# A change to a kernel

A Trainium2 kernel in Tile. Each change is traced through the code before it is run; then its result is given, and at the end why.

## The inputs

From the reference program:

~~~python
D_MODEL = 1024
BATCH = 1
SEQ = 2048
DEPTH = 1
DEC_BATCH = 1
DEC_SEQ = 32
PAST_LEN = 1024
CHUNK = 64
BAND_CHUNKS = 8
WINDOW_A = BAND_CHUNKS * CHUNK
H_A = 8
HD_A = 64
MAX_REL = 128
H_B = 4
DK_B = 64
DV_B = 128
GK_RANK = 16
GK_NORM = 16.0
GLA_BLOCK = 16
D_FF = 2816
CONV_W = 3
EPS = 1e-6
NEG_INF = -1e30
W_A = H_A * HD_A
W_BK = H_B * DK_B
W_BV = H_B * DV_B
IN_SIZES = (W_A, W_A, W_A, W_BK, W_BK, W_BV, W_BV, GK_RANK, D_MODEL, D_MODEL)
D_IN = 3 * W_A + 2 * W_BK + 2 * W_BV + GK_RANK + 2 * D_MODEL
kernel_name = 'hybrid_chunkband_gla_convffn_step'
_drawn_inputs = setup_inputs
def setup_inputs(seed: int = 0) -> dict:
    key = jax.random.key(seed)
    ks = jax.random.split(key, 26)
    kv_rows = min(WINDOW_A, PAST_LEN)
    def nrm(k, shape, scale):
        return jax.random.normal(k, shape, jnp.float32) * scale
    return {
        'x_prompt': nrm(ks[0], (BATCH, SEQ, D_MODEL), 1.0),
        'x_sample': nrm(ks[1], (DEC_BATCH, DEC_SEQ, D_MODEL), 1.0),
        'cache_k_a': nrm(ks[2], (DEPTH, DEC_BATCH, kv_rows, H_A, HD_A), 1.0),
        'cache_v_a': nrm(ks[3], (DEPTH, DEC_BATCH, kv_rows, H_A, HD_A), 1.0),
        'state_gla': nrm(ks[4], (DEPTH, DEC_BATCH, H_B, DK_B, DV_B), 1.0),
        'state_conv': nrm(ks[5], (DEPTH, DEC_BATCH, CONV_W - 1, 2 * D_FF), 1.0),
        'c_prompt': nrm(ks[6], (BATCH, D_MODEL), 1.0),
        'c_sample': nrm(ks[7], (DEC_BATCH, D_MODEL), 1.0),
        'w_ada': nrm(ks[8], (DEPTH, D_MODEL, 6 * D_MODEL), 0.5 * D_MODEL ** -0.5),
        'b_ada': nrm(ks[9], (DEPTH, 6 * D_MODEL), 0.01),
        'g_pre_mix': 1.0 + nrm(ks[10], (DEPTH, D_MODEL), 0.05),
        'g_post_mix': 1.0 + nrm(ks[11], (DEPTH, D_MODEL), 0.05),
        'g_pre_ffn': 1.0 + nrm(ks[12], (DEPTH, D_MODEL), 0.05),
        'g_post_ffn': 1.0 + nrm(ks[13], (DEPTH, D_MODEL), 0.05),
        'w_in': nrm(ks[14], (DEPTH, D_MODEL, D_IN), D_MODEL ** -0.5),
        'w_gk2': nrm(ks[15], (DEPTH, GK_RANK, W_BK), GK_RANK ** -0.5),
        'b_gk': nrm(ks[16], (DEPTH, W_BK), 0.1),
        'rel_bias': nrm(ks[17], (DEPTH, H_A, 2 * MAX_REL + 1), 0.5),
        'g_gla': 1.0 + nrm(ks[18], (DEPTH, DV_B), 0.05),
        'w_br_a': nrm(ks[19], (DEPTH, W_A, D_MODEL), W_A ** -0.5),
        'w_br_b': nrm(ks[20], (DEPTH, W_BV, D_MODEL), W_BV ** -0.5),
        'w_out': nrm(ks[21], (DEPTH, D_MODEL, D_MODEL), D_MODEL ** -0.5),
        'w_up': nrm(ks[22], (DEPTH, D_MODEL, 2 * D_FF), D_MODEL ** -0.5),
        'w_dw': nrm(ks[23], (DEPTH, CONV_W, 2 * D_FF), CONV_W ** -0.5),
        'b_dw': nrm(ks[24], (DEPTH, 2 * D_FF), 0.01),
        'w_down': nrm(ks[25], (DEPTH, D_FF, D_MODEL), D_FF ** -0.5),
    }
def setup_inputs(seed=0):
    import zlib
    import numpy as np
    out = dict(_drawn_inputs(seed))
    spreads = {}
    factors = {'g_post_mix': 4.072, 'g_post_ffn': 3.934, 'rel_bias': 3.326, 'g_gla': 3.955, 'b_dw': 8.0}
    for name, (base, spread) in spreads.items():
        noise = np.random.default_rng([zlib.crc32(name.encode()), seed]).standard_normal(out[name].shape)
        drawn = base * np.exp(spread * noise) if base else spread * noise
        out[name] = __import__('jax').numpy.asarray(drawn.astype(out[name].dtype))
    for name, factor in factors.items():
        out[name] = (out[name] * factor).astype(out[name].dtype)
    return out
~~~

## The kernel

This version passes the check below. Parts that the changes do not touch are left out, as marked.

~~~python
from contextlib import ExitStack
import numpy as np
import concourse.bass as bass
import concourse.tile as tile
from concourse import mybir
from concourse.masks import make_identity
from concourse._compat import with_exitstack
F32 = mybir.dt.float32
F32R = mybir.dt.float32r
U8 = mybir.dt.uint8
AF = mybir.ActivationFunctionType
OP = mybir.AluOpType
AX = mybir.AxisListType
PSUM = bass.MemoryType.PSUM
DRAM = bass.MemoryType.DRAM
D = 1024
KD = 8
TP, TS = 2048, 32
T = TP + TS
NT = 17
HA, HD = 8, 64
FF = 2816
MF = 22
EPS = 1e-6
NEG = -1e30
NCOL = 1552
NB = 416
ND = 260
WIN = 5136
def rows_of(t):
    return 128 if t < 16 else TS
def dap(ap, offset, dims):
    return bass.AP(tensor=ap.tensor, offset=ap.offset + offset, ap=dims)
def f32(ap):
    return ap.bitcast(F32)
def parts(c0, n):
    out = []
    if c0 < TP:
        out.append((0, min(n, TP - c0), 0))
    if c0 + n > TP:
        out.append((max(0, TP - c0), n, 1))
    return out
@with_exitstack
def encoder_step(ctx: ExitStack, tc: tile.TileContext, I, O):
    nc = tc.nc
    def pool(st, name, bufs=1, **kw):
        return st.enter_context(tc.tile_pool(name=name, bufs=bufs, reuse_waits="tile", **kw))
    def split(hi, lo, src, keep=False):
        i = nc.scalar.activation(hi, src, AF.Copy)
        if keep:
            tc.keep_in_program_order(i)
        nc.vector.tensor_sub(lo, src, f32(hi))
    def mm3(out, terms, first=True, last=True):
        n = len(terms)
        for i, (ah, al, bh, bl) in enumerate(terms):
            nc.tensor.matmul(out, ah, bh, start=first and i == 0, stop=False)
            nc.tensor.matmul(out, ah, bl, start=False, stop=False)
            nc.tensor.matmul(out, al, bh, start=False, stop=last and i == n - 1)
    ctx.enter_context(tc.manual_schedule(engines={mybir.EngineType.PE}))
    consts = pool(ctx, "consts")
    dram = ctx.enter_context(tc.tile_pool(name="dram", bufs=1, space=DRAM))
    ident = consts.tile([128, 128], F32, name="ident")
    make_identity(nc, ident)
    eps = consts.tile([128, 1], F32, name="eps")
    nc.vector.memset(eps, EPS)
    onef = consts.tile([128, 128], F32, name="onef")
    nc.vector.memset(onef, 1.0)
    ones = consts.tile([128, 128], F32R, name="ones")
    nc.vector.tensor_copy(ones, onef)
    mod = consts.tile([128, 6, KD, 2], F32, name="mod")
    bada = consts.tile([128, 6, KD], F32, name="bada")
    gch = consts.tile([128, 4, KD], F32, name="gch")
    sc = consts.tile([128, KD, 2], F32, name="sc")
    ct = consts.tile([128, KD, 2], F32, name="ct")
    nc.sync.dma_start(ct, I["cT"])
    nc.sync.dma_start(bada, I["b_ada"])
    nc.sync.dma_start(gch, I["g_ch"])
    nc.scalar.activation(sc, ct, AF.Sigmoid)
    nc.vector.tensor_mul(sc, sc, ct)
    def ln_exp_table():
        tc.keep_in_program_order(nc.scalar.preload_act_table_set("natural_log_exp_and_others"))
    qs = dram.tile([HA, 128, T], F32, name="qs")
    ks = dram.tile([HA, 128, T], F32, name="ks")
    qbT = dram.tile([256, T], F32, name="qbT")
    kbT = dram.tile([256, T], F32, name="kbT")
    sgT = dram.tile([2048, T], F32, name="sgT")
    vn = dram.tile([T, NCOL], F32, name="vn")
    nbD = dram.tile([HA, 128, 256], F32, name="nbD")
    modD = dram.tile([2, 4 * D], F32, name="modD")
    yaT = dram.tile([512, T], F32, name="yaT")
    ybT = dram.tile([512, T], F32, name="ybT")
# ... lines 92 to 97 stand in the diff
        nc.vector.tensor_add(m, src, bada[:, v, ks_].unsqueeze(2).to_broadcast([128, n, 2]))
        g = {1: 0, 2: 1, 4: 2, 5: 3}.get(v)
        if g is not None:
            gg = gch[:, g, ks_].unsqueeze(2).to_broadcast([128, n, 2])
            nc.vector.scalar_tensor_tensor(m, m, 1.0 if v in (1, 4) else 0.0, gg, op0=OP.add, op1=OP.mult)
    def rstd_bcast(pl, pps, tag, s, n, w, bufs=1):
        sh = pl.tile([128, w], F32R, name="sh", tag="sh")
        sl = pl.tile([128, w], F32R, name="sl", tag="sl")
        split(sh[:, :n], sl[:, :n], s)
        def finish():
            p = pps.tile([128, 512], F32, name="pst", tag=tag)
            nc.tensor.matmul(p[:, :n], ones, sh[:, :n], start=True, stop=False)
            nc.tensor.matmul(p[:, :n], ones, sl[:, :n], start=False, stop=True)
            r0 = pl.tile([128, w], F32, name="rst0", tag="sh")
            t = pl.tile([128, w], F32, name="rstt", tag="sl")
            r = pl.tile([128, w], F32, name="rstd", tag="rstd", bufs=bufs)
            nc.scalar.activation(r0[:, :n], p[:, :n], AF.Ln, bias=eps, scale=1.0 / D)
            nc.scalar.activation(r0[:, :n], r0[:, :n], AF.Exp, scale=-0.5)
            nc.vector.scalar_tensor_tensor(t[:, :n], p[:, :n], D * EPS, r0[:, :n], op0=OP.add, op1=OP.mult)
            nc.vector.scalar_tensor_tensor(t[:, :n], t[:, :n], -0.5 / D, r0[:, :n], op0=OP.mult, op1=OP.mult)
            nc.vector.scalar_tensor_tensor(r[:, :n], t[:, :n], 1.5, r0[:, :n], op0=OP.add, op1=OP.mult)
            return r[:, :n]
        return finish
    w_in = I["w_in"]
    TA = 4 * NB
    arena = pool(ctx, "arena")
    hA = [arena.tile([128, KD, TA], F32R, name=f"hA{x}") for x in range(2)]
    hB = []
    def h_at(x, k, c0, n):
        return hA[x][:, k, c0:c0 + n] if c0 < TA else hB[x][:, k, c0 - TA:c0 - TA + n]
    ar2 = ctx.enter_context(ExitStack())
    mix = ctx.enter_context(ExitStack())
    psm = pool(mix, "psm", bufs=2, space=PSUM)
    def w_pieces(wp, c0, n, w, kp, wr=2):
        hi = wp.tile([128, KD, w], F32R, name="wh", tag="wh")
        lo = wp.tile([128, KD, w], F32R, name="wl", tag="wl")
        def piece(kk):
            raw = wp.tile([128, kp, w], F32, name="wr", tag="wr", bufs=wr)
            nc.sync.dma_start(raw[:, :, :n], dap(w_in, kk * 128 * WIN + c0, [[WIN, 128], [128 * WIN, kp], [1, n]]))
            nc.scalar.activation(hi[:, kk:kk + kp, :n], raw[:, :, :n], AF.Copy)
            nc.vector.tensor_sub(lo[:, kk:kk + kp, :n], raw[:, :, :n], f32(hi[:, kk:kk + kp, :n]))
        return (hi, lo), [lambda kk=kk: piece(kk) for kk in range(0, KD, kp)]
    def load_w(wp, c0, n, w, kp, wr=2):
        hl_, steps = w_pieces(wp, c0, n, w, kp, wr)
        for f in steps:
            f()
        return hl_
    def t_evac(stg, kind, c, b, p):
        cols = slice(NB * b, NB * b + NB)
        if kind in "qk":
            qh = stg.tile([128, NB], F32R, name="qh", tag="qh")
            ql = stg.tile([128, NB], F32R, name="ql", tag="ql")
            if kind == "q":
                nc.scalar.activation(qh, p, AF.Copy, scale=0.125)
                nc.vector.scalar_tensor_tensor(ql, p, 0.125, f32(qh), op0=OP.mult, op1=OP.subtract)
            else:
                split(qh, ql, p)
            dst = qs if kind == "q" else ks
            for x, r0, q_ in ((qh, 0, nc.scalar), (ql, 64, nc.sync)):
# ... lines 157 to 166 left out
        if kind == "g":
            nc.scalar.activation(x, p, AF.Tanh, scale=0.5)
            dst = sgT
        elif kind == "Q":
            nc.scalar.activation(x, p, AF.Copy, scale=0.125)
            dst = qbT
        else:
            nc.vector.tensor_copy(x, p)
            dst = kbT
# ... lines 176 to 178 left out
    NH = 208
    late_w = {}
    with ExitStack() as st:
# ... lines 182 to 195 left out
        XK = {}
        POOL = {2: (1, 3, 5, 7)}
        def prep_load(hb, q_=nc.sync):
# ... lines 199 to 203 left out
        def prep_stats(hb, add):
            sq = pp.tile([128, 2, NH], F32, name="sq", tag="sq", bufs=2)
# ... lines 206 to 259 left out
        first = [("Q", 1536), ("K", 1792)]
        w0, steps = zip(*[w_pieces(wp, c0, 256, 272, 2, 2) for _, c0 in first])
# ... lines 262 to 266 left out
            return [psx.tile([128, 512], F32, name="px", tag="px") for _ in range(4)]
# ... lines 268 to 276 left out
        r0 = fin0()
# ... lines 278 to 329 left out
        f3 = fins.pop(3)()
# ... lines 331 to 392 left out
            acc = wa.tile([128, 2, 512], F32, name="acc", tag="acc")
# ... lines 394 to 443 left out
        def side():
            yield from bias_tables()
            for blk in range(4, 12):
                yield from mod_late(blk)
            yield
            yield from mod_turn()
        side_ = side()
        n_chunks = [(512, 2048), (768, 2304), (1024, 2560), (1280, 2816), (0, 1024), (256, 1280)]
        for x, (c0, w0_) in enumerate(n_chunks):
# ... lines 453 to 468 left out
        for x, (kind, c, c0) in enumerate(chunks):
# ... lines 470 to 483 left out
        for _ in range(n):
# ... lines 485 to 545 left out
            ah = gp.tile([128, 256], F32R, name="ah", tag="ah")
            al = gp.tile([128, 256], F32R, name="al", tag="al")
# ... lines 548 to 609 left out
            po = pO.tile([128, 4, 128], F32, name="po", tag="po")
# ... lines 611 to 660 left out
        def step(gen):
            if gen is not None:
                next(gen, None)
# ... lines 664 to 698 left out
    SEG = 348
    W = SEG + 2
    def area(a, at, k, n):
        return a[:, at:at + k * n].rearrange("p (k n) -> p k n", k=k)
    def gates_of(dp, b, m):
        sg = dp.tile([128, 2, ND], F32, name="sgd", tag="sgd", bufs=4)
        for x, (src, r0) in enumerate(((sgT, 128 * m), (mbT, 128 * m))):
# ... lines 706 to 716 left out
        return hi, lo, [gates_of(dp, b, m) for m in range(3)]
    with ExitStack() as st:
# ... lines 719 to 724 left out
        psY = pool(att_st, "psY", space=PSUM)
# ... lines 726 to 760 left out
                def values():
                    nc.scalar.activation(vs[:, :, 0, :], vr, AF.Copy)
                    nc.gpsimd.tensor_sub(vs[:, :, 1, :], vr, f32(vs[:, :, 0, :]))
# ... lines 764 to 857 left out
            py = psY.tile([128, 256], F32, name="py", tag="py")
# ... lines 859 to 876 left out
                    def values(kt_):
                        return Vg[kt_ // 4][1][:, kt_ % 4].rearrange("p a d -> p (a d)")
# ... lines 879 to 892 left out
            ya = at_.tile([64, 256], F32, name="ya", tag="ya", bufs=2)
# ... lines 894 to 901 left out
        fA, fB = [[x.rearrange("p k t -> p (k t)") for x in h] for h in (hA, hB)]
# ... lines 903 to 925 left out
        def raw_y(src, n, b):
            out = []
            for k, tag in ((0, "wh"), (2, "wl")):
                raw = wt.tile([128, KD, 128], F32R, name="ybr", tag=tag)
                raw = f32(raw.rearrange("p a b -> p (a b)")[:, :2 * n]).rearrange("p (k n) -> p k n", k=2)
# ... lines 931 to 943 left out
        def branch_b():
            was = iter([(k, half) for half in range(2) for k in range(4)])
            for b in range(5):
                cols = slice(NB * b, NB * b + NB)
                for m in range(KD):
                    ms = slice(128 * m, 128 * m + 128)
                    if b == 0 and m in (0, 2, 4):
                        load_wb(m // 2 + 1)
                    if b < 4 and m == 2:
                        raws = raw_y(ybT, NB, b + 1)
                    if b < 4 and m == 4:
                        split_y(yb_[b + 1], raws)
                    if b == 4 and m == 1:
                        raws = raw_y(yaT, ND, 0)
# ... lines 958 to 964 left out
                    wh, wl = [x[:, :, 128 * (m % 2):128 * (m % 2) + 128] for x in wb_[m // 2]]
                    for k in range(4):
                        mm3(p[:, :NB], [(wh[:, k], wl[:, k], yb_[b][0][:, k], yb_[b][1][:, k])],
                            first=k == 0, last=k == 3)
# ... lines 969 to 982 left out
        def ustep(u):
            if u is not None:
                next(u)
# ... lines 986 to 994 left out
        whole = (3 * left + sum(own)) / len(units)
        due = 0.0
        for x, (h, g) in enumerate(units):
# ... lines 998 to 1006 left out
            events.sort(key=lambda e: e[0])
            for _, gen in events:
                if gen is not None:
                    next(gen, None)
            for _ in cur:
                pass
        att_st.close()
        pX = pool(ctx, "mhl", side="right")
        mhl = pX.tile([128, 12 * W], F32R, name="mhl", tag="mhl")
        mh, ml = area(mhl, 0, KD, ND), area(mhl, KD * ND, KD, ND)
        fp0 = pool(ctx, "ff0", side="right")
        s1 = ctx.enter_context(ExitStack())
        dp = pool(s1, "dD1", side="right")
        loads = block_loads(dp, 0, ya_)
        pull(filler, 1 << 20)
    mix.close()
    psX = pool(ctx, "psX", bufs=2, space=PSUM)
    psY = pool(ctx, "psY", bufs=3, space=PSUM)
    psR = pool(ctx, "psR", space=PSUM)
    s3 = ctx.enter_context(ExitStack())
    d3 = pool(s3, "dD3")
    ln_exp_table()
    def last_weights():
        raws = []
        for k in range(4, KD):
            if k % 2 == 0:
                raw = d3.tile([128, KD, ND], F32, name="wq", tag="oD", bufs=2).rearrange("p k n -> p (k n)")
            raws.append(raw[:, D * (k % 2):D * (k % 2) + D])
            nc.sync.dma_start(raws[-1], I["w_out"][128 * k:128 * k + 128, :])
        for k in range(4, KD):
            for c in range(0, D, 256):
                split(wo_[0][k][:, c:c + 256], wo_[1][k][:, c:c + 256], raws[k - 4][:, c:c + 256])
                yield
    def merge(b, loads, step, each=lambda m: None):
        hi, lo, sgs = loads
        for m in range(KD):
            ms = slice(128 * m, 128 * m + 128)
            each(m)
# ... lines 1045 to 1051 stand in the diff
            nc.scalar.activation(mh[:, m], sg[:, 0], AF.Copy, scale=0.5)
            nc.vector.scalar_tensor_tensor(ml[:, m], sg[:, 0], 0.5, f32(mh[:, m]), op0=OP.mult, op1=OP.subtract)
            if m < KD - 2 and m % 2 == 0:
                step()
    def project(b, step):
        t0 = ND * b
        o = d3.tile([128, KD, ND], F32, name="oD", tag="oD", bufs=2)
        sa = d3.tile([128, ND], F32, name="sa", tag="sa")
        def mms(p, m, ks_):
            ms = slice(128 * m, 128 * m + 128)
            mm3(p[:, :ND], [(wo_[0][k][:, ms], wo_[1][k][:, ms], mh[:, k], ml[:, k]) for k in ks_],
                first=ks_[0] == 0, last=ks_[-1] == KD - 1)
        head = [psY.tile([128, 512], F32, name="po", tag="po") for _ in range(3)]
        for k in range(KD - 1):
            next(rest, None)
            for m, p in enumerate(head):
                mms(p, m, [k])
        for m in range(KD):
            if m < 3:
                p = head[m]
                mms(p, m, [KD - 1])
            else:
                p = psY.tile([128, 512], F32, name="po", tag="po")
                mms(p, m, range(KD))
            nc.scalar.copy(o[:, m], p[:, :ND])
            if m == 0:
                nc.scalar.activation(sa, p[:, :ND], AF.Square)
            else:
                sq = d3.tile([128, ND], F32, name="sqD", tag="sqD", bufs=2)
                nc.scalar.activation(sq, p[:, :ND], AF.Square)
                nc.vector.tensor_add(sa, sa, sq)
            step()
            if m >= 2:
                step()
        return norms(t0, o, rstd_bcast(d3, psR, "pr", sa, ND, ND))
    def norms(t0, o, fin):
        def load(m):
            xt = d3.tile([128, ND], F32, name="xD", tag="xD", bufs=3)
            nc.sync.dma_start(xt, I["xT"][128 * m:128 * m + 128, t0:t0 + ND])
            return xt
        xs = [load(m) for m in range(2)]
        yield
        yield
        r = fin()
        sa = d3.tile([128, ND], F32, name="sa2", tag="sa2")
        for m in range(KD):
            if m + 2 < KD:
                xs.append(load(m + 2))
            for a, e, s in parts(t0, ND):
                nc.vector.scalar_tensor_tensor(o[:, m, a:e], o[:, m, a:e], mod[:, 2, m, s:s + 1], r[:, a:e],
                                               op0=OP.mult, op1=OP.mult)
            nc.gpsimd.tensor_add(o[:, m], o[:, m], xs[m])
            if m == 0:
                nc.scalar.activation(sa, o[:, m], AF.Square)
            else:
                sq = d3.tile([128, ND], F32, name="sqD", tag="sqD", bufs=2)
                nc.scalar.activation(sq, o[:, m], AF.Square)
                nc.vector.tensor_add(sa, sa, sq)
            nc.sync.dma_start(x1T[128 * m:128 * m + 128, t0:t0 + ND], o[:, m])
            if m < KD - 1:
                yield
        fin = rstd_bcast(d3, psR, "pr", sa, ND, ND)
        yield
        yield
        yield
        yield
        r = fin()
        for m in range(KD):
            h2 = d3.tile([128, ND], F32, name="h2", tag="h2", bufs=2)
            mul = nc.gpsimd if m % 2 else nc.vector
            mul.tensor_mul(h2, o[:, m], r)
            for a, e, s in parts(t0, ND):
# ... lines 1124 to 1136 stand in the diff
            for _ in range(2):
                next(rest, None)
    for b in range(NBLK - 1):
        merge(b, loads, step, each)
        loads = block_loads(dp, b + 1)
# ... lines 1142 to 1374 stand in the diff
    t = np.arange(128)[None, :]
    inter = s <= t
    end = s > t
    def level(w):
        mid = t // (2 * w) * (2 * w) + w
        return np.where(t >= mid, (s >= mid) & (s <= t), (s > t) & (s < mid))
    mid = t // 32 * 32 + 15
    diag = np.where(t > mid, (s > mid) & (s <= t), 0.0) - np.where(t < mid, (s > t) & (s <= mid), 0.0)
    cmat = np.concatenate([x.astype(np.float32) for x in (inter, end, level(64), level(32), diag)], axis=1)
    cmask = ((s // 32 == t // 32) & (s <= t)).astype(np.float32)
    return cmat, cmask
_OUTS = {"yT": (1024, 2080), "k_aT": (512, 544), "v_a": (544, 512), "gla_prompt": (256, 128),
         "gla_sample": (256, 128), "conv": (128, 44, 4)}
def kernel(**inputs):
    import concourse.bacc as bacc
    from concourse.bass_utils import run_bass_kernel_spmd
    a = {k: np.asarray(v) for k, v in inputs.items()}
    h = {k: a[k][0] for k in ("w_ada", "w_in", "w_br_a", "w_br_b", "w_out", "w_up", "w_down", "g_gla")}
    h["xT"] = np.concatenate([a["x_prompt"][0], a["x_sample"][0]], 0).T
# ... lines 1394 to 1407 left out
    arrays, I, O = {}, {}, {}
    for k, v in h.items():
        v = np.ascontiguousarray(v)
        arrays[f"in_{k}_dram"] = v
        I[k] = nc.dram_tensor(f"in_{k}_dram", v.shape, mybir.dt.from_np(v.dtype), kind="ExternalInput").ap()
    for k, shape in _OUTS.items():
        O[k] = nc.dram_tensor(f"out_{k}_dram", shape, F32, kind="ExternalOutput").ap()
    with tile.TileContext(nc) as tc:
        encoder_step(tc, I, O)
    r = run_bass_kernel_spmd(nc, [arrays], core_ids=[0]).results[0]
    r = {k: r[f"out_{k}_dram"] for k in _OUTS}
    y = np.ascontiguousarray(r["yT"].T)
    k = np.ascontiguousarray(r["k_aT"].T).reshape(544, 8, 64)
    v = r["v_a"].reshape(544, 8, 64)
    conv = np.ascontiguousarray(r["conv"].transpose(2, 1, 0)).reshape(4, 5632)
    gla = [r[x].reshape(1, 1, 4, 64, 128) for x in ("gla_prompt", "gla_sample")]
    return (y[None, :2048], y[None, 2048:], k[None, None, :512], v[None, None, :512], gla[0], conv[None, None, :2],
            k[None, None, 512:], v[None, None, 512:], gla[1], conv[None, None, 2:])
~~~

## The check

Each version is built for the chip and then run in the instruction-level simulator with its race detector on. The run must end, and the outputs must be finite and agree with the reference within bounds. A version can fail by a data race, a semaphore race, a deadlock, NaN or inf, wrong values, a read of memory that it has not written, or a refusal by the build. The simulator fills memory that was never written with NaN and refuses most reads of bytes that still belong to an earlier tile. Tile gives a tile its slot at its first write; tiles of one tag take their slots in the order in which the code first writes them, while other ready work may be reordered; a deadlock over slots is found when the kernel is built.

## Change 1, to the kernel above

~~~diff
--- before.py
+++ after.py
@@ -92,6 +92,8 @@
     mbT = dram.tile([D, T], F32, name="mbT")
     x1T = dram.tile([D, T], F32, name="x1T")
     h2T = dram.tile([D, T], F32, name="h2T")
+    hT = dram.tile([3, 4, 512, 350], F32, name="hT")
+    actD = dram.tile([3, MF, 128, 2, 348], F32, name="actD")
     def mod_finish(v, k0, n, src):
         ks_ = slice(k0, k0 + n)
         m = mod[:, v, ks_, :]
@@ -1045,7 +1047,9 @@
             if m + 3 < KD:
                 sgs.append(gates_of(dp, b, m + 3))
             sg = sgs[m]
-            p = psX.tile([128, 512], F32, name="px", tag=f"x{m % 2}")
+            if m % 2 == 0:
+                ad = psX.tile([128, 2, 512], F32, name="ad", tag="ad")
+            p = ad[:, m % 2]
             mm3(p[:, :ND], [(wa_[0][k][:, ms], wa_[1][k][:, ms], hi[:, k], lo[:, k]) for k in range(4)])
             nc.vector.scalar_tensor_tensor(sg[:, 0], sg[:, 0], 1.0, p[:, :ND], op0=OP.add, op1=OP.mult)
             nc.gpsimd.tensor_add(sg[:, 0], sg[:, 0], sg[:, 1])
@@ -1124,13 +1128,56 @@
                 nc.scalar.activation(h2[:, a:e], h2[:, a:e], AF.Identity, bias=mod[:, 3, m, s:s + 1],
                                      scale=mod[:, 4, m, s:s + 1])
             nc.sync.dma_start(h2T[128 * m:128 * m + 128, t0:t0 + ND], h2)
+            if m == KD - 1:
+                ndone[0] += 1
             if m % 2:
                 yield
     NBLK = T // ND
     queue = []
+    ndone = [0]
+    lens = (SEG, SEG, SEG - 2, SEG - 2, SEG - 2, SEG - 2)
+    segs = [(sum(lens[:i]), n) for i, n in enumerate(lens)]
+    WP = (W, W - 2, W)
+    def load_h(raw, pieces, w):
+        for x, k, i in pieces:
+            t0 = segs[i][0]
+            rows = h2T[128 * k:128 * k + 128, :]
+            r = raw[:, x]
+            if i == 0:
+                nc.gpsimd.memset(r[:, 0:2], 0.0)
+                nc.sync.dma_start(r[:, 2:w], rows[:, 0:w - 2])
+            elif i < 5:
+                nc.sync.dma_start(r[:, 0:w], rows[:, t0 - 2:t0 - 2 + w])
+            else:
+                o = TP - t0 + 2
+                nc.sync.dma_start(r[:, 0:o], rows[:, t0 - 2:TP])
+                nc.gpsimd.memset(r[:, o:o + 2], 0.0)
+                nc.sync.dma_start(r[:, o + 2:o + 2 + TS], rows[:, TP:T])
+    def h_tile():
+        return fp0.tile([128, 2, W], F32, name="ht", tag="ht", bufs=3)
+    def sums(p):
+        w = WP[p]
+        for j in range(4):
+            x, y = h_tile(), h_tile()
+            load_h(x, [(0, j, 2 * p), (1, j, 2 * p + 1)], w)
+            load_h(y, [(0, 4 + j, 2 * p), (1, 4 + j, 2 * p + 1)], w)
+            yield
+            x0, x1, y0, y1 = x[:, 0, :w], x[:, 1, :w], y[:, 0, :w], y[:, 1, :w]
+            nc.gpsimd.tensor_sub(x0, x1, x0)
+            nc.gpsimd.tensor_sub(x1, y1, x1)
+            nc.gpsimd.tensor_sub(y1, y1, x0)
+            nc.gpsimd.tensor_sub(y0, y0, y1)
+            for i, v in ((0, x), (2, y)):
+                nc.sync.dma_start(dap(hT, ((4 * p + i) * 512 + 128 * j) * W, [[W, 128], [512 * W, 2], [1, w]]), v[:, :, :w])
+            yield
+    sumq = [(3, sums(0)), (6, sums(1)), (8, sums(2))]
+    def sum_step():
+        while sumq and ndone[0] >= sumq[0][0] and next(sumq[0][1], 1) == 1:
+            sumq.pop(0)
     def step():
         while queue and next(queue[0], 1) == 1:
             queue.pop(0)
+        sum_step()
     rest = last_weights()
     def each(m):
         if m >= 2:
@@ -1142,233 +1189,346 @@
         queue.append(project(b, step))
     merge(NBLK - 1, loads, step)
     s1.close()
-    lens = (SEG, SEG, SEG - 2, SEG - 2, SEG - 2, SEG - 2)
-    segs = [(sum(lens[:i]), n) for i, n in enumerate(lens)]
-    fp = pool(ctx, "ff", side="right")
+    ffst = ctx.enter_context(ExitStack())
+    fp = pool(ffst, "ff", side="right")
     cw = fp0.tile([128, 44, 4], F32, name="cw")
     stT = fp0.tile([128, 44, 2], F32, name="stT")
     uc = fp0.tile([128, 44, 4], F32, name="uc")
     nc.sync.dma_start(cw, I["conv_w"])
     nc.sync.dma_start(stT, I["conv_st"])
-    H2 = [[area(fA[1], KD * W * (2 * i + x), KD, W) for x in range(2)] for i in range(2)]
-    WU = [[[area(fA[0], c + 1024 * (2 * x + y), KD, 128) for y in range(2)] for x in range(2)] for c in (9216, 4096)]
-    WD = [[a[:, c + D * y:c + D * y + D] for y in range(2)]
-          for a, c in ((fA[0], 0), (fA[0], 2048), (fA[1], 4 * KD * W))]
-    ACT = [mhl[:, 2 * W * i:2 * W * i + 2 * W].rearrange("p (y w) -> p y w", y=2) for i in range(6)]
-    def load_seg(i):
-        t0, n = segs[i]
-        last = t0 + n == T
-        hi, lo = H2[i % 2]
-        w = 2 + n + (2 if last else 0)
+    OPS = ("B11", "T2", "T1", "B21", "T3", "B22", "T4")
+    HP = [[area(a, c + 4 * W * x, 4, W) for x in range(2)]
+          for a, c in [(fA[1], 8 * W * i) for i in range(4)] + [(fA[0], 8 * W * i) for i in range(4)]
+          + [(fB[0], 0), (fB[1], 0)]]
+    HB = {"B11": (0, 0), "B21": (4, 0), "B22": (4, 1)}
+    HT = {"T1": 0, "T3": 1, "T4": 2, "T2": 3}
+    HO = {}
+    def load_ops(todo):
+        raws = {}
+        def load(i):
+            p, x, j = todo[i]
+            w = WP[p]
+            raws[i] = raw = h_tile()
+            if x in HB:
+                k, s = HB[x]
+                load_h(raw, [(y, k + j + y, 2 * p + s) for y in range(2)], w)
+            else:
+                nc.sync.dma_start(raw[:, :, :w], dap(hT, ((4 * p + HT[x]) * 512 + 128 * j) * W,
+                                                     [[W, 128], [128 * W, 2], [1, w]]))
+        todo = [(p, x, j) for p, x in todo for j in (0, 2)]
+        load(0)
+        if len(todo) > 1:
+            load(1)
+        yield
+        for i, (p, x, j) in enumerate(todo):
+            if i + 2 < len(todo):
+                load(i + 2)
+            hi, lo = HO[p, x] = HP[(7 * p + OPS.index(x)) % 10]
+            w = WP[p]
+            split(hi[:, j:j + 2, :w], lo[:, j:j + 2, :w], raws.pop(i)[:, :, :w])
+            yield
+    RING = [(fA[0], 9216 + 1024 * i) for i in range(4)] + [(fB[1], 2048)] + [(fB[1], 1024 * i) for i in range(2)] \
+        + [(fB[0], 1024 * i) for i in range(3)] + [(fA[1], 11200 + 1024 * i) for i in range(2)]
+    nring = [0]
+    def ring():
+        a, c = RING[nring[0] % len(RING)]
+        nring[0] += 1
+        return [area(a, c + 512 * x, 4, 128) for x in range(2)]
+    f2 = None
+    ups = iter([(p, m) for p in range(3) for m in range(MF)])
+    RU, WO, srcs = [], {}, [fp]
+    def load_up():
+        for p, m in ups:
+            raws = []
+            src = srcs[-1]
+            srcs.insert(0, srcs.pop())
+            for x in range(2):
+                raw = src.tile([128, KD, 128], F32, name="wur", tag=f"wur{x}")
+                nc.sync.dma_start(raw, dap(I["w_up"], x * FF + 128 * m, [[2 * FF, 128], [128 * 2 * FF, KD], [1, 128]]))
+                raws.append(raw)
+            RU.append((p, m, raws))
+            break
+    def weights():
+        while RU:
+            p, m, (a, g) = RU.pop(0)
+            a11, a12, a21, a22 = a[:, 0:4], a[:, 4:8], g[:, 0:4], g[:, 4:8]
+            s = [fp.tile([128, 4, 128], F32, name=f"s{i}", tag=f"s{i}") for i in range(4)]
+            for x, y in (("A11", a11), ("S2", s[1]), ("S1", s[0]), ("A12", a12), ("S3", s[2]), ("S4", s[3]), ("A22", a22)):
+                if x == "A11":
+                    nc.gpsimd.tensor_add(s[0], a21, a22)
+                    nc.gpsimd.tensor_sub(s[1], s[0], a11)
+                elif x == "S1":
+                    nc.gpsimd.tensor_sub(s[2], a11, a21)
+                    nc.gpsimd.tensor_sub(s[3], a12, s[1])
+                hi, lo = WO[p, m, x] = ring()
+                nc.scalar.activation(hi, y, AF.Copy)
+                sub = nc.gpsimd if x == "A22" else nc.vector
+                sub.tensor_sub(lo, y, f32(hi))
+                if x == "A22":
+                    load_up()
+                yield
+    U3 = fp.tile([128, W], F32, name="u3")
+    def prod(out, p, m, x, y, first):
+        wh, wl = WO[p, m, x]
+        hi, lo = HO[p, y]
+        w = WP[p]
+        for k in range(4):
+            for i, (l_, r_) in enumerate(((wh, hi), (wh, lo), (wl, hi))):
+                nc.tensor.matmul(out[:, :w], l_[:, k], r_[:, k, :w], start=first and k == 0 and i == 0,
+                                 stop=k == 3 and i == 2, skip_group_check=True)
+    def conv_outputs(u, c):
+        o = TP - segs[5][0] + 2
+        nc.vector.tensor_copy(u[:, o:o + 2], stT[:, c, :])
+        nc.vector.tensor_copy(uc[:, c, 0:2], u[:, o - 2:o])
+        nc.vector.tensor_copy(uc[:, c, 2:4], u[:, o + TS:o + TS + 2])
+    def conv(y, u, c, o):
+        nc.scalar.activation(y[:, :, :o], u[:, :, 2:2 + o], AF.Identity, bias=cw[:, c, 3:4], scale=cw[:, c, 2:3])
+        for j in (1, 0):
+            nc.vector.scalar_tensor_tensor(y[:, :, :o], u[:, :, j:j + o], cw[:, c, j:j + 1], y[:, :, :o],
+                                           op0=OP.mult, op1=OP.add)
+    def g_half(p, m, b, p1, ya):
+        w = WP[p]
+        o = w - 2
+        prod(b, p, m, "A22", "T4", False)
+        nc.vector.tensor_add(CG[:, 0, :w], b[:, :w], p1[:, 0, :w])
+        conv(YG, CG, m + MF, o)
+        nc.vector.tensor_mul(ya[:, :, :o], ya[:, :, :o], YG[:, :, :o])
+        nc.sync.dma_start(actD[p, m, :, :, :o], ya[:, :, :o])
+    def up(p, m, prev, side):
+        w = WP[p]
+        o = w - 2
+        ad = psX.tile([128, 2, 512], F32, name="ad", tag="ad")
+        p1, ya = P1[m % 2], YA[m % 2]
+        prod(ad[:, 0], p, m, "A11", "B11", True)
+        nc.scalar.copy(p1[:, 0, :w], ad[:, 0, :w])
+        side()
+        if prev:
+            g_half(*prev)
+        side()
+        b = psY.tile([128, 512], F32, name="po", tag="po")
+        prod(b, p, m, "S2", "T2", True)
+        nc.vector.tensor_add(U2[:, 0, :w], b[:, :w], p1[:, 0, :w])
+        side()
+        prod(ad[:, 1], p, m, "S1", "T1", True)
+        nc.scalar.copy(P5[:, 0, :w], ad[:, 1, :w])
+        side()
+        prod(ad[:, 0], p, m, "A12", "B21", False)
+        side()
+        prod(b, p, m, "S3", "T3", False)
+        nc.vector.tensor_add(U3[:, :w], b[:, :w], p1[:, 0, :w])
+        nc.gpsimd.tensor_add(CG[:, 1, :w], U3[:, :w], P5[:, 0, :w])
+        if p == 2:
+            conv_outputs(CG[:, 1], m + MF)
+        side()
+        prod(ad[:, 1], p, m, "S4", "B22", False)
+        nc.vector.tensor_add(ad[:, 1, :w], ad[:, 1, :w], U2[:, 0, :w])
+        if p == 2:
+            conv_outputs(ad[:, 1], m)
+        conv(ya, ad, m, o)
+        nc.scalar.activation(ya[:, :, :o], ya[:, :, :o], AF.Gelu_apprx_tanh)
+        side()
+        return p, m, b, p1, ya
+    AP_ = [(fA[1], i) for i in range(3, 8)] + [(fA[0], i) for i in range(9)] + [(fB[0], 0), (fB[0], 1)] \
+        + [(fB[1], 0), (fB[1], 1)] + [(fA[1], i) for i in (0, 1, 2, 8)]
+    AO, WD = {}, {}
+    def load_acts(p):
+        o = WP[p] - 2
+        raws = {}
         def load(k):
-            raw = fp0.tile([128, W], F32, name="h2r", tag="h2r", bufs=4)
-            rows = h2T[128 * k:128 * k + 128, :]
-            if t0 == 0:
-                nc.gpsimd.memset(raw[:, 0:2], 0.0)
-                nc.sync.dma_start(raw[:, 2:2 + n], rows[:, 0:n])
-            elif not last:
-                nc.sync.dma_start(raw[:, 0:2 + n], rows[:, t0 - 2:t0 + n])
-            else:
-                o = TP - t0 + 2
-                nc.sync.dma_start(raw[:, 0:o], rows[:, t0 - 2:TP])
-                nc.gpsimd.memset(raw[:, o:o + 2], 0.0)
-                nc.sync.dma_start(raw[:, o + 2:o + 2 + TS], rows[:, TP:T])
-            return raw
-        def steps():
-            raws = [load(k) for k in range(3)]
+            if k < MF:
+                raws[k] = h_tile()
+                nc.sync.dma_start(raws[k][:, :, :o], actD[p, k, :, :, :o])
+        load(0)
+        load(1)
+        yield
+        for k in range(MF):
+            load(k + 2)
+            a, i = AP_[k]
+            hi, lo = AO[p, k] = [a[:, 4 * SEG * i + 2 * SEG * x:4 * SEG * i + 2 * SEG * (x + 1)]
+                                 .rearrange("p (s w) -> p s w", s=2) for x in range(2)]
+            split(hi[:, :, :o], lo[:, :, :o], raws.pop(k)[:, :, :o])
             yield
-            for k in range(KD):
-                if k + 3 < KD:
-                    raws.append(load(k + 3))
-                nc.scalar.activation(hi[:, k, :w], raws[k][:, :w], AF.Copy)
-                sub = nc.gpsimd if i < 2 and k % 2 else nc.vector
-                sub.tensor_sub(lo[:, k, :w], raws[k][:, :w], f32(hi[:, k, :w]))
+    def down_weights():
+        RING[:] = [(fr, 1024 * i) for i in range(5)]
+        nring[0] = 0
+        todo = [(p, m, q) for p in range(3) for m in range(KD) for q in range(3)]
+        raws = []
+        def load():
+            if todo:
+                p, m, q = todo.pop(0)
+                n = min(8, MF - 8 * q)
+                raw = f2.tile([128, KD, 128], F32, name="wdr", tag=f"wur{q_[0] % 2}")
+                q_[0] += 1
+                nc.sync.dma_start(raw[:, :n], dap(I["w_down"], 1024 * q * D + 128 * m, [[D, 128], [128 * D, n], [1, 128]]))
+                raws.append((p, m, q, n, raw))
+        q_ = [0]
+        load()
+        load()
+        while raws:
+            p, m, q, n, raw = raws.pop(0)
+            for j in range(0, n, 4):
+                e = min(4, n - j)
+                hi, lo = WD[p, m, 2 * q + j // 4] = ring()
+                split(hi[:, :e], lo[:, :e], raw[:, j:j + e])
+                if j + 4 >= n:
+                    load()
                 yield
-        return (hi, lo, t0, w, last), steps()
-    ups = iter([m for _ in range(3) for m in range(MF)])
-    downs = iter([m for _ in range(3) for m in range(MF)])
-    RU, RD, DW, nwd = [], [], {}, [0]
-    def load_up():
-        for m in ups:
-            for x in range(2):
-                raw = fp.tile([128, KD, 128], F32, name="wur", tag="wur", bufs=2)
-                nc.sync.dma_start(raw, dap(I["w_up"], x * FF + 128 * m, [[2 * FF, 128], [128 * 2 * FF, KD], [1, 128]]))
-                RU.append((raw, WU[m % 2][x]))
-            break
-    def split_up(keep=False):
-        if RU:
-            raw, w = RU.pop(0)
-            split(w[0], w[1], raw, keep)
-    def load_down():
-        for m in downs:
-            raw = fp.tile([128, D], F32, name="wdr", tag="wdr", bufs=2)
-            nc.sync.dma_start(raw, I["w_down"][128 * m:128 * m + 128, :])
-            RD.append((m, raw))
-            break
-    def split_down():
-        m, raw = RD.pop(0)
-        DW[m] = w = WD[nwd[0] % 4]
-        nwd[0] += 1
-        split(w[0], w[1], raw)
-    def conv_outputs(p, c, o):
-        nc.vector.tensor_copy(p[:, o:o + 2], stT[:, c, :])
-        nc.vector.tensor_copy(uc[:, c, 0:2], p[:, o - 2:o])
-        nc.vector.tensor_copy(uc[:, c, 2:4], p[:, o + TS:o + TS + 2])
-    pending = []
-    AS, nact = {}, [0]
-    f2 = None
-    def up(m, si, H, side=lambda: None):
-        hi, lo, t0, n, last = H[si]
-        ys = []
-        o = n - 2
-        for x in range(2):
-            c = m + MF * x
-            wh, wl = WU[m % 2][x]
-            p = psX.tile([128, 512], F32, name="px", tag=f"x{x}")
-            mm3(p[:, :n], [(wh[:, k], wl[:, k], hi[:, k, :n], lo[:, k, :n]) for k in range(KD)])
-            if last:
-                conv_outputs(p, c, TP - t0 + 2)
-            y = fp.tile([128, W], F32, name=f"y{x}", tag=f"y{x}", bufs=2)
-            nc.scalar.activation(y[:, :o], p[:, 2:n], AF.Identity, bias=cw[:, c, 3:4], scale=cw[:, c, 2:3])
-            nc.vector.scalar_tensor_tensor(y[:, :o], p[:, 1:n - 1], cw[:, c, 1:2], y[:, :o],
-                                           op0=OP.mult, op1=OP.add)
-            nc.vector.scalar_tensor_tensor(y[:, :o], p[:, 0:n - 2], cw[:, c, 0:1], y[:, :o],
-                                           op0=OP.mult, op1=OP.add)
-            ys.append(y)
-            side()
-        nc.scalar.activation(ys[0][:, :o], ys[0][:, :o], AF.Gelu_apprx_tanh)
-        nc.vector.tensor_mul(ys[0][:, :o], ys[0][:, :o], ys[1][:, :o])
-        a = AS[m, si] = ACT[nact[0] % 8]
-        nact[0] += 1
-        split(a[:, 0, :o], a[:, 1, :o], ys[0][:, :o])
-        side()
-    def down(g, si, H, side=lambda: None):
-        ms = (2 * g, 2 * g + 1)
-        final = g == MF // 2 - 1
-        hi, lo, t0, n, last = H[si]
-        o = n - 2
-        ac = ACC[si]
-        for m in range(KD):
-            cs = slice(128 * m, 128 * m + 128)
-            p = psY.tile([128, 512], F32, name="po", tag="po")
-            mm3(p[:, :o], [(DW[k][0][:, cs], DW[k][1][:, cs], AS[k, si][:, 0, :o], AS[k, si][:, 1, :o])
-                           for k in ms])
-            if g == 0:
-                nc.scalar.copy(ac[:, m, :o], p[:, :o])
-            else:
-                nc.vector.tensor_add(ac[:, m, :o], ac[:, m, :o], p[:, :o])
-            if final:
-                if m == 0:
-                    sa = f2.tile([128, W], F32, name="saF", tag="saF")
-                    nc.scalar.activation(sa[:, :o], ac[:, m, :o], AF.Square)
-                else:
-                    sq = f2.tile([128, W], F32, name="sqF", tag="sqF", bufs=3)
-                    nc.scalar.activation(sq[:, :o], ac[:, m, :o], AF.Square)
-                    nc.vector.tensor_add(sa[:, :o], sa[:, :o], sq[:, :o])
-                for a, e, t, s in token_cols(t0, o, last):
-                    nc.scalar.activation(ac[:, m, a:e], ac[:, m, a:e], AF.Copy, scale=mod[:, 5, m, s:s + 1])
-            side()
-        if final:
-            pending.append(post(rstd_bcast(f2, psR, "pr", sa[:, :o], o, W), ac, o, t0, last))
-    def token_cols(t0, o, last):
-        if last:
-            e = TP - t0
-            return [(0, e, t0, 0), (e + 2, o, TP, 1)]
-        return [(0, o, t0, 0)]
-    def post(fin, ac, o, t0, last):
-        cols = token_cols(t0, o, last)
-        def rows(dst, m):
-            return [dap(dst, 128 * m * T + t, [[T, 128], [128 * T, 2], [1, e - a]]) for a, e, t, s in cols]
-        def x1_load(m):
-            x1 = f2.tile([128, 2, W], F32, name="x1", tag="x1", bufs=4)
-            for (a, e, t, s), src in zip(cols, rows(x1T, m)):
-                nc.sync.dma_start(x1[:, :, a:e], src)
-            return x1
-        xs = [x1_load(m) for m in range(0, KD, 2)]
-        for _ in range(4):
-            yield
-        ln_exp_table()
-        r = fin()
-        for _ in range(2):
-            yield
-        for m in range(KD):
-            x = xs[m // 2]
-            i = nc.vector.tensor_mul(ac[:, m, :o], ac[:, m, :o], r)
-            tc.keep_in_program_order(i)
-            for a, e, t, s in cols:
-                add = nc.vector if last and m % 2 else nc.gpsimd
-                add.tensor_add(ac[:, m, a:e], ac[:, m, a:e], x[:, m % 2, a:e])
-            if m % 2:
-                for (a, e, t, s), dst in zip(cols, rows(O["yT"], m - 1)):
-                    nc.sync.dma_start(dst, ac[:, m - 1:m + 1, a:e])
-            if m < KD - 1:
-                yield
-    def stepper(q, n=1):
-        def run():
-            for _ in range(n):
-                while q and next(q[0], 1) == 1:
-                    q.pop(0)
-        return run
-    hq = []
-    hstep = stepper(hq)
-    H = []
-    for i in range(2):
-        h, steps = load_seg(i)
-        H.append(h)
-        hq.append(steps)
-    hstep()
+    def all_weights():
+        yield from weights()
+        yield from down_weights()
+    wq = all_weights()
     load_up()
-    hq.insert(1, (split_up(True) for _ in range(2)))
+    hq = [load_ops([(0, x) for x in OPS[:4]])]
+    def hstep():
+        while hq and next(hq[0], 1) == 1:
+            hq.pop(0)
+    early = [5]
     def first():
         step()
         hstep()
+        if early[0]:
+            early[0] -= 1
+            next(wq)
     queue.append(project(NBLK - 1, first))
-    load_up()
-    load_down()
-    for sb in range(3):
-        def side():
-            if sb == 0:
+    for _ in range(2):
+        next(wq)
+    hq.append(load_ops([(0, x) for x in OPS[4:]]))
+    while hq:
+        hstep()
+    work = pX.tile([128, 12 * W], F32, name="work", tag="mhl")
+    def mhl_area(i, n):
+        return work[:, W * i:W * i + W * n].rearrange("p (x w) -> p x w", w=W)
+    def mhl_flat(c):
+        return work[:, c:c + 2 * SEG].rearrange("p (x w) -> p x w", w=SEG)
+    YA = [mhl_area(0, 2), mhl_area(2, 2)]
+    CG, YG = mhl_area(4, 2), mhl_area(6, 2)
+    P1 = [mhl_area(8, 1), mhl_area(9, 1)]
+    P5, U2 = mhl_area(10, 1), mhl_area(11, 1)
+    prev = None
+    for p in range(3):
+        for m in range(MF):
+            def side():
                 step()
-            hstep()
-            stepper(pending)()
-        for m in range(MF):
-            split_up()
-            split_up()
-            load_up()
-            split_down()
-            load_down()
-            if m < MF - 1:
-                for si in range(2):
-                    while m == 0 and len(hq) > 1 - si:
-                        hstep()
-                    up(m, si, H, side)
-                if sb == 0 and m == 2:
-                    while queue:
-                        step()
-                    s3.close()
-                    ar2.close()
-                    f2 = pool(ctx, "ff2")
-                    ACC = [f2.tile([128, KD, W], F32, name=f"acc{i}") for i in range(2)]
-                    more = f2.tile([128, 4 * W], F32R, name="act2")
-                    WD.append([fA[0][:, 8192:8192 + D], f2.tile([128, D], F32R, name="wd3")])
-                    ACT += [area(more, 2 * W * i, 2, W) for i in range(2)]
-                ready = 1 if sb == 0 and m < 4 else 0
-                if m >= 2 and m % 2 == ready and m < MF - 2:
-                    for si in range(2):
-                        down(m // 2 - 1, si, H)
-        nH = []
-        for si in range(2):
-            up(MF - 1, si, H, side)
-            if sb < 2:
-                h, steps = load_seg(2 * sb + 2 + si)
-                nH.append(h)
-                hq.append(steps)
-            down(MF // 2 - 2 + si, 0, H, side)
-        for g in (2, 1):
-            down(MF // 2 - g, 1, H, side)
-        H = nH
+                next(wq, None)
+                hstep()
+            if p < 2:
+                if m in (14, 16, 18):
+                    hq.append(load_ops([(p + 1, OPS[(m - 14) // 2])]))
+                elif m == MF - 1:
+                    hq.append(load_ops([(p + 1, x) for x in OPS[3:]]))
+            prev = up(p, m, prev, side)
+            if p == 0 and f2 is None and not queue:
+                s3.close()
+                f2 = pool(ctx, "ff2")
+                fr = f2.tile([128, 5 * 1024], F32R, name="ring")
+                RING[:] = [(fr, 1024 * i) for i in range(5)] + [(fA[0], 11200 + 1024 * i) for i in range(2)] \
+                    + [(fA[1], 11200 + 1024 * i) for i in range(2)]
+                nring[0] = 0
+                srcs.append(f2)
+                load_up()
+            if p == 2 and m == MF - 2:
+                hq.append(load_acts(0))
+    g_half(*prev)
+    ffst.close()
+    f3 = pool(ctx, "f3", side="right")
+    S2 = 2 * SEG
+    acc_ = f3.tile([128, 4, 2, SEG], F32, name="acc")
+    ACC = [acc_[:, m] for m in range(4)] + [mhl_flat(S2 * m) for m in range(4)]
+    sa, sq, rs = [f3.tile([128, 2, SEG], F32, name=x) for x in ("saF", "sqF", "rsF")]
+    sh, sl = [a[:, 9 * 2 * S2:9 * 2 * S2 + S2].rearrange("p (s w) -> p s w", s=2) for a in fA]
+    ln_exp_table()
+    def cols_of(p):
+        t0 = segs[2 * p][0]
+        if p < 2:
+            return [(0, t0, WP[p] - 2, 2, 0)]
+        t1 = segs[5][0]
+        return [(0, t0, SEG - 2, 1, 0), (SEG, t1, TP - t1, 1, 0), (SEG + TP - t1 + 2, TP, TS, 1, 1)]
+    def post(p):
+        o = WP[p] - 2
+        cols = cols_of(p)
+        def move(x, dst, m, load):
+            for a, t, n, k, s in cols:
+                d = dap(dst, 128 * m * T + t, [[T, 128], [n, k], [1, n]])
+                if k == 2:
+                    y = x[:, :, :n]
+                else:
+                    y = x[:, a // SEG:a // SEG + 1, a % SEG:a % SEG + n]
+                nc.sync.dma_start(*((y, d) if load else (d, y)))
+        places = [mhl_flat(S2 * (4 + i)) for i in range(2)]
+        if p == 2:
+            places += [h_tile()[:, :, :SEG] for _ in range(3)]
+        xs = {}
+        def x1_load(m):
+            if m < KD:
+                xs[m] = places[m % len(places)]
+                move(xs[m], x1T, m, True)
+        for m in range(len(places)):
+            x1_load(m)
+        split(sh[:, :, :o], sl[:, :, :o], sa[:, :, :o])
+        for _ in range(3):
+            yield
+        for s in range(2):
+            q = psY.tile([128, 512], F32, name="po", tag="po")
+            nc.tensor.matmul(q[:, :o], ones, sh[:, s, :o], start=True, stop=False)
+            nc.tensor.matmul(q[:, :o], ones, sl[:, s, :o], start=False, stop=True)
+            r0, t = sq[:, s, :o], rs[:, s, :o]
+            nc.scalar.activation(r0, q[:, :o], AF.Ln, bias=eps, scale=1.0 / D)
+            nc.scalar.activation(r0, r0, AF.Exp, scale=-0.5)
+            nc.vector.scalar_tensor_tensor(t, q[:, :o], D * EPS, r0, op0=OP.add, op1=OP.mult)
+            nc.vector.scalar_tensor_tensor(t, t, -0.5 / D, r0, op0=OP.mult, op1=OP.mult)
+            nc.vector.scalar_tensor_tensor(t, t, 1.5, r0, op0=OP.add, op1=OP.mult)
+            yield
+        for m in range(KD):
+            a = ACC[m]
+            if p < 2:
+                nc.vector.scalar_tensor_tensor(a[:, :, :o], a[:, :, :o], mod[:, 5, m, 0:1], rs[:, :, :o],
+                                               op0=OP.mult, op1=OP.mult)
+            else:
+                af, rf = [x.rearrange("p s w -> p (s w)") for x in (a, rs)]
+                e = cols[2][0]
+                for c0, c1, s in ((0, e, 0), (e, S2, 1)):
+                    nc.vector.scalar_tensor_tensor(af[:, c0:c1], af[:, c0:c1], mod[:, 5, m, s:s + 1], rf[:, c0:c1],
+                                                   op0=OP.mult, op1=OP.mult)
+            add = nc.vector if p == 2 and m % 2 else nc.gpsimd
+            add.tensor_add(a[:, :, :o], a[:, :, :o], xs[m][:, :, :o])
+            move(a, O["yT"], m, False)
+            x1_load(m + len(places))
+            yield
+    pending = []
+    def pend():
+        while pending and next(pending[0], 1) == 1:
+            pending.pop(0)
+    for p in range(3):
+        o = WP[p] - 2
+        for m in range(KD):
+            if m == KD - 1 and p < 2:
+                hq.append(load_acts(p + 1))
+            ad = psX.tile([128, 2, 512], F32, name="ad", tag="ad")
+            for k in range(MF):
+                while (p, k) not in AO:
+                    hstep()
+                while (p, m, k // 4) not in WD:
+                    next(wq)
+                wh, wl = WD[p, m, k // 4]
+                ah, al = AO[p, k]
+                for s in range(2):
+                    mm3(ad[:, s, :o], [(wh[:, k % 4], wl[:, k % 4], ah[:, s, :o], al[:, s, :o])],
+                        first=k == 0, last=k == MF - 1)
+                if k % 4 == 3:
+                    next(wq, None)
+                if m == KD - 1:
+                    hstep()
+                if k % 2:
+                    pend()
+            x = sq if m else sa
+            nc.scalar.activation(x[:, :, :o], ad[:, :, :o], AF.Square)
+            nc.scalar.copy(ACC[m][:, :, :o], ad[:, :, :o])
+            if m:
+                nc.vector.tensor_add(sa[:, :, :o], sa[:, :, :o], sq[:, :, :o])
+        pending.append(post(p))
+        pend()
     while pending:
-        stepper(pending)()
+        pend()
     nc.sync.dma_start(O["conv"], uc)
 def _shape_constants():
     s = np.arange(128)[:, None]
~~~

### Trace

1. Hunks in order.
 - DRAM tiles `hT` [3,4,512,350] and `actD` [3,22,128,2,348] are added.
 - `merge` takes half of a two-bank `ad` tile from `psX` instead of tags x0/x1.
 - `norms` counts `ndone`. `load_h`, `h_tile` (tag ht, 3 slots of 2800 B) and `sums` form sums of h2 columns, driven by `step`.
 - The feed-forward part is rewritten as seven products over 2x2 blocks. Operands go to `HP` and weights to `RING`, both views of fA/fB. `work` sits on tag mhl, and `f2` holds `fr`.
 - The down product becomes a separate pass with `AP_` areas, `down_weights`, pool `f3` and a new `post`.

2. Algebra. `sums` gives x0 = B12-B11 = T1, x1 = B22-B12 = T3, y1 = B22-T1 = T2 and y0 = B21-T2, the negated T4. `HT` maps T1:0, T3:1, T4:2, T2:3, which matches the stores i=0 (x) and i=2 (y). Weights: S1 = a21+a22, S2 = S1-a11, S3 = a11-a21, S4 = a12-S2. ad0 = A11·B11 + A12·B21. ad1 = S1·T1 + S4·B22, plus U2 = P1+P6. CG1 = P6+P7+P1+P5. CG0 = P6+P7+A22·(-T4)+P1. All four are the right blocks.

3. PSUM. `psX` has 2 tiles of 2 banks, `psY` 3 and `psR` 1: eight banks. `ad[:, 0]` is read by `scalar.copy` and accumulated afterwards with start=False. The Trainium skill's PSUM page allows a synchronised read in the middle of a group, and no other start falls in that bank. The in-place `tensor_add(ad[:, 1...], ad[:, 1...], U2...)` has one PSUM input and writes fp32. Closed.

4. Are the h2 columns ready? sums(0) needs tokens below 696 and waits for 3 blocks (780). sums(1) needs 1388 and waits for 6 (1560). sums(2) waits for all 8. `norms` yields 2+7+4+4 = 17 times, and merge+project steps 3+14 = 17 times, so sums(0) and sums(1) (9 calls each) finish before `project(7)` ends. sums(2) runs in pass 0, well before its operands are loaded in pass 1.

5. Could tag ht deadlock with 3 slots? `x` and `y` are first written next to each other. An operand tile held before them is freed by its own split, which needs neither of them. No cycle appears.

6. `HP` rotation: pass 0 uses areas 0..6; pass 1 uses 7,8,9,0,1,2,3; pass 2 uses 4..9,0. At m=21 of pass 0, B21 of pass 1 goes into area 0 at the second `side()`, after `prod(A11,B11)` is issued. T3 goes into area 1 after S2·T2, B22 into area 2 after S1·T1, and T4 into area 3 in the next `up`. Each overwrite follows the last read.

7. `RING`, first stretch. Five pieces come from `first` and two from the loop, so seven pieces (all of m=0) precede the first `up`. Each `up` has seven `side()` calls, so `up(m)` writes the pieces of m+1. norms(7) empties the queue at step 18, inside `up(0,2)`, so the ring is replaced after m=2, with pieces 0..27 written. Is an old piece still needed? S4 of m=3 is piece 26, old slot 26 mod 12 = 2, at fA[0] 11264..12288. New pieces 28..32 go to `fr`. Piece 33, at the sixth `side()` of `up(0,3)`, goes to fA[0] 11200..12224. `prod(ad[:, 1], p, m, "S4", "B22", False)` of m=3 comes after that `side()`, so it multiplies overwritten weights. Piece 34 likewise covers A22 of m=3 (12288..13312). These are finite wrong values for one block of segments 0 and 1.

8. `RING`, end. In `up(2,21)` no up weights remain, so all seven sides call `down_weights`, whose ring has five slots. Pieces 5 and 6 land on slots 0 and 1, which hold WD[0,0,0] and WD[0,0,1], before the down loop starts. The first `side()` also replaces `fr` slot 0, which holds S4 of the last m (index 460-28 = 432, 432 mod 9 = 0). These are further wrong values, certain in program order.

9. Down activations. `AP_` has 5+9+2+2+4 = 22 places of 1392. During `up(2,21)`, k=0..4 go to fA[1] 4176..11136, outside area 0. k=5 goes to fA[0] 0..1392 (B11's area) at the seventh side, after B11's last read. `sh`/`sl` start at 12528, where the nine places of fA end. Closed.

10. `post`, first passes. `places` are two flat parts of `work`, 2784..4176, once the end of YG, P1, P5 and U2. With p<2, `cols_of` is one entry of two segments, and `move` loads all of `:n` with n = o. Everything read by the add is loaded.

11. `post(2)`. o = WP[2]-2 = 348. `cols_of(2)` gives (0, 1388, 346), (348, 1734, 314) and (664, 2048, 32). `move` therefore loads x[:,0,0:346], x[:,1,0:314] and x[:,1,316:348]. Columns x[:,0,346:348] and x[:,1,314:316] are not loaded. Yet `add.tensor_add(a[:, :, :o], a[:, :, :o], xs[m][:, :, :o])` reads 0:348 of both halves.
 Who wrote those four columns? For m=0 and 1 the place is `work`, the same tile, where P1 (2800..3500), P5 (3500..3850) and U2 (3850..4200) left bytes, with YG below 2800. For m=2,3,4 and 7 the place is a new `h_tile()`, added by `places += [h_tile()[:, :, :SEG] for _ in range(3)]`. Its only writers are the `x1_load` DMAs. The slot's bytes at those columns come from `load_acts` tiles of the same tag, or were written by nobody. Does anything fill them first? No memset stands there; `load_h` has memsets, but for its own tiles. The removed `post` added only over each `(a, e)` range of `cols`, so it never read the gap. At m=2 the add reads bytes that still belong to an earlier tile.

12. Do the unloaded columns matter for the output? `move(a, O["yT"], ...)` stores only the three ranges, so the junk sums are not stored. The read itself is still made, and the check refuses it whatever becomes of the result.

13. Space. The old `ff` and `ff2` held two 11 KiB accumulators, four x1 buffers and more. The new `fr` (20 KiB), two wur tags (8 KiB) and `f3` (about 19 KiB, after `ff` closes) are no larger. `work` has mhl's size and its slot is free after `project(7)`. No refusal follows from the printed lines.

14. Weighing. Steps 7 and 8 give wrong values on every schedule, but they would only show when the outputs are compared after a completed run. Step 11 is also certain, and it stops the run at the add of m=2 in the last `post`, before any comparison. The forecast is a refused read of another tile's bytes, with wrong values as the second candidate.

Verdict before the run: it reads memory that it has not written, or goes out of bounds (chance of passing: 3 in 100).

### Result

The version read memory that it had not written, or went out of bounds.

~~~text
RuntimeError: Attempt to read data for sbuf tensor ht_35342 (id: 3392) accessed memory that's potentially conflicting with
  - ht_34024 (line 1157, id: 3366)
~~~

## Trying a fix

Step 11: reader `ht_35342` is the first extra `places` tile of `post(2)`; `ht_34024`, from line 1157, is `load_acts(2)`'s k=19 tile. Adding by `cols` cures that. Steps 7 and 8 also hold: seven early pieces overrun both rings; four fit, so `early` becomes 2.

~~~diff
--- before.py
+++ after.py
@@ -1383,5 +1383,5 @@
         while hq and next(hq[0], 1) == 1:
             hq.pop(0)
-    early = [5]
+    early = [2]
     def first():
         step()
@@ -1491,5 +1491,8 @@
                                                    op0=OP.mult, op1=OP.mult)
             add = nc.vector if p == 2 and m % 2 else nc.gpsimd
-            add.tensor_add(a[:, :, :o], a[:, :, :o], xs[m][:, :, :o])
+            for c, t, n, k, s in cols:
+                h = slice(c // SEG, c // SEG + k)
+                y = a[:, h, c % SEG:c % SEG + n]
+                add.tensor_add(y, y, xs[m][:, h, c % SEG:c % SEG + n])
             move(a, O["yT"], m, False)
             x1_load(m + len(places))
~~~

The add now reads only columns that `move` loaded. With four pieces ahead, the new ring starts at S3 of m=3, sparing its S4 and A22. In the last `up`, four down pieces take slots whose S1, A12, S3 and S4 were already read; A22 waits in the fifth. Each piece still precedes its product. No space is added. The remaining risk is a value fault that the stopped run hid, so a pass is likely but not sure. Chance of passing: 80 in 100.

The patched version passed the check.

The patched version was not run on a chip. The pass confirms the two edits together, and neither was run alone. The patch cures the read, since `add.tensor_add` now touches only loaded columns, and by program order both ring overruns. It gives up three early weight pieces and, in `post(2)`, one merged add per m. The k=19 identification is an inference: it takes the ids, 26 apart, as counting SBUF tiles.

## Why change 1 failed

The deciding rule is the check's own: the simulator refuses most reads of bytes that still belong to an earlier tile, even where the result is never stored. Before the change, the adds followed the same ranges as the loads.

By the code, a chip would not be harmed by this read: the junk sums stay in their own columns. The ring overruns differ: Tile orders an overwrite only against accesses that stand before it in the program, so a product issued after it reads the new weights, on a chip too.

The trace in hindsight. Step 11 decided it, and for the right cause. One detail of it is false: P1, P5 and U2 "left bytes" in the two `work` places. By `post(2)` those are overwritten. `post(0)` loads 0:348 of both halves, all of 2784..4176, and `post(1)` loads 0:346. The stale columns therefore hold x1 values: 346:348 from `post(0)` and 314:316 from `post(1)`. The finding does not move.

The counts of steps 7 and 8 hold by the printed code. Their wrong values were never compared, because the run stopped first.

The result settles the doubts of steps 5 and 13 over building. Step 13 compared space without a full sum.

To carry over. When operations over separate column ranges are merged into one over the whole width, check that loads, fills or other writes of every operand tile cover that width in every block, including gap columns that are never stored.
